# A change to a kernel

A Trainium2 kernel in raw Bass. Each change is traced through the code before it is run; then its result is given, and at the end why.

## The inputs

From the reference program:

~~~python
D_MODEL = 1024
BATCH = 1
SEQ = 1024
DEPTH = 1
N_HEADS = 8
N_KV_HEADS = 2
HEAD_DIM = 64
ATTN_WIDTH = N_HEADS * HEAD_DIM
CONV_CH = D_MODEL - ATTN_WIDTH
N_IDX_HEADS = 8
IDX_DIM = 64
TOPK_MAX = 256
CONV_K = 31
D_FF = 4 * D_MODEL
ROPE_THETA = 500000.0
Q_BLOCK = 128
EPS = 1e-6
SPLITS = (ATTN_WIDTH, N_KV_HEADS * HEAD_DIM, N_KV_HEADS * HEAD_DIM,
          N_IDX_HEADS * IDX_DIM, IDX_DIM, N_IDX_HEADS, 2 * CONV_CH)
D_IN = ATTN_WIDTH + 4 * N_KV_HEADS * HEAD_DIM // 2 + N_IDX_HEADS * IDX_DIM + IDX_DIM + N_IDX_HEADS + 2 * CONV_CH
CHUNK = 64
MIX_WIDTH = D_MODEL
POOL_WIDTH = D_MODEL // 2
POOL_GROUPS = 4
POOL_GROUP_DIM = POOL_WIDTH // POOL_GROUPS
POOL_WINDOWS = (2, 4, 8, 16)
GDN_WIDTH = MIX_WIDTH - POOL_WIDTH
GDN_HEADS = 4
GDN_HEAD_DIM = GDN_WIDTH // GDN_HEADS
CONV_WIDTH = 4
D_FF_2 = 4 * D_MODEL
IN_WIDTH = POOL_WIDTH + 4 * GDN_WIDTH + 2 * GDN_HEADS
_drawn_inputs = setup_inputs
def setup_inputs(seed=0):
    out = dict(first_inputs(seed))
    for name, value in second_inputs(seed + 1).items():
        if name != "x":
            out[name + "_2"] = value
    return out
def setup_inputs(seed=0):
    import zlib
    import numpy as np
    out = dict(_drawn_inputs(seed))
    spreads = {}
    factors = {'b_ada': 3.071,
     'g_mix': 8.0,
     'conv_b': 30.944,
     'conv_norm_g': 23.09,
     'conv_norm_b': 43.07,
     'g_mlp': 5.419,
     'norm_mix_2': 3.5,
     'gdn_norm_2': 22.654,
     'norm_mlp_2': 11.621,
     'norm_final_2': 7.854,
     'pool_scale_2': 3.428}
    for name, (base, spread) in spreads.items():
        noise = np.random.default_rng([zlib.crc32(name.encode()), seed]).standard_normal(out[name].shape)
        drawn = base * np.exp(spread * noise) if base else spread * noise
        out[name] = __import__('jax').numpy.asarray(drawn.astype(out[name].dtype))
    for name, factor in factors.items():
        out[name] = (out[name] * factor).astype(out[name].dtype)
    return out
~~~

## The kernel

This version passes the check below. Parts that the changes do not touch are left out, as marked.

~~~python
from contextlib import ExitStack
import numpy as np
import concourse.bass as bass
from concourse import mybir
ALU = mybir.AluOpType
ACT = mybir.ActivationFunctionType
AX = mybir.AxisListType
F32 = mybir.dt.float32
F32R = mybir.dt.float32r
I32 = mybir.dt.int32
P = 128
S = 1024
D = 1024
NT = S // P
NK = D // P
HALF = 512
DFF = 4 * D
EPS = 1e-6
NH, NKV, HD = 8, 2, 64
# ... lines 20 to 22 left out
ROT = HD // 4
HROT = ROT // 2
# ... lines 25 to 39 left out
IDX_TILES = [t for t in range(NT) if (t + 1) * P > TOPK]
# ... lines 41 to 45 left out
VEC = {}
# ... lines 47 to 50 left out
    VEC[_name] = (_n, _n + _rows)
    _n += _rows
NVEC = _n
def build(nc, a, out):
    with ExitStack() as ctx:
        sems = {}
        def sem(name):
            if name not in sems:
                sems[name] = ctx.enter_context(nc.semaphore(name))
            return sems[name]
        BASE = 16512
        AX_, ARAW, AWHI, AWLO, AH, AU, AC = (BASE + 1024 * n for n in (0, 32, 48, 64, 80, 144, 176))
        def at(name, shape, dt, offset):
            return nc.alloc_sbuf_tensor_at(name, shape, dt, offset=offset).ap()
        K1 = 1024
        x = at("x", [P, NT, D], F32, AX_)
        raw = at("raw", [P, 4, 1024], F32, ARAW)
        w_hi = at("w_hi", [P, 4, 1024], F32R, AWHI)
        w_lo = at("w_lo", [P, 4, 1024], F32R, AWLO)
        h_hi = at("h_hi", [P, NK, S], F32R, AH)
        h_lo = at("h_lo", [P, NK, S], F32R, AH + 32 * K1)
        xn = at("xn", [P, NT, D], F32, AU)
        h_f = at("h_f", [P, NK, S], F32, AH + 32 * K1)
# ... lines 74 to 107 left out
        ident = small("ident", [P, P])
        ones = small("ones", [P, P])
        vec = small("vec", [P, P])
        cw = small("cw", [P, P])
        cw2 = small("cw2", [P, TAPS * 12])
        mod = small("mod", [P, 6 * NK])
        csil = small("csil", [P, NK])
        eps = small("eps", [P, 1])
        zero = small("zero", [P, 1])
        scl = small("scl", [P, 2, NK])
# ... lines 118 to 120 left out
        cosv = small("cosv", [P, NT, HROT])
# ... lines 122 to 144 left out
        AD = off[0]
        tmp2 = at("tmp2", [P, 2, HALF], F32, AD)
# ... lines 147 to 159 left out
        junk = at("junk", [P, 2, D], F32, AD + 4 * K1)
# ... lines 161 to 171 stand in the diff
        zc = at("zc", [P, GH, S], F32, AU + 16 * K1)
# ... lines 173 to 183 left out
        for i, base in enumerate((AH, AH + 32 * K1, AWHI)):
# ... lines 185 to 187 left out
        ps = nc.alloc_psum_tensor("ps", [P, 8, HALF], F32).ap()
        def v3(ap, n):
            return ap.rearrange("p (n m) -> p n m", n=n)
        def vcol(name, i=0):
            return vec[:, VEC[name][0] + i:VEC[name][0] + i + 1]
        def vcols(name):
            return vec[:, VEC[name][0]:VEC[name][1]]
        def kp(name):
# ... lines 196 to 203 stand in the diff
            if kind == "tm":
# ... lines 205 to 209 left out
            else:
                c0 = COL_CU + (j % 2) * CONV_CH + (j // 2) * P
                cu_slot[j] = len(used)
# ... lines 213 to 234 stand in the diff
        assert len(used) == W_FIRST
        raw_in = [sem(f"raw_in{r}") for r in range(4)]
# ... lines 237 to 255 left out
        PAIRED = [("x", 0), ("x", 1), ("z", 0), ("x", 2), ("z", 1), ("x", 3), ("z", 2), ("z", 3)]
# ... lines 257 to 263 stand in the diff
            ch_read.append({"pool": ("pool_u", c + 1), "qkv": ("taps", 3 * (c + 1)), "z": ("z_silu", c + 1)}[kind])
            ch_free.append({"pool": ("pm_out", c + 1), "qkv": ("l2_done", c + 1) if c < 2 * GH else ("conv_silu", c + 1),
# ... lines 266 to 268 left out
        SETS = 3
# ... lines 270 to 309 left out
        PER_CU = len(INDEX) // len(INDEX_CU)
# ... lines 311 to 321 left out
        LN_BANK = (1, 7)
# ... lines 323 to 331 stand in the diff
                n = NH * t + i
                MICRO.append(("scores", t, i))
                if 1 <= t < NT - 1 and i == 4:
                    MICRO.append(("split_q", t + 1, 0))
# ... lines 336 to 343 stand in the diff
                    MICRO.append(("wsplit", WSPLIT_SLOTS[n], 0))
                MICRO.append(("exp", t, i))
                MICRO += [(kind, half, 0) for kind, half in LN_SLOTS.get(n, [])]
                if n:
                    MICRO.append(("values",) + last)
                for ti, at_slots in TOPK_SLOTS.items():
# ... lines 350 to 357 stand in the diff
                if t and i == 1:
                    MICRO.append(("out", t - 1, 0))
# ... lines 360 to 368 left out
        for kind, t, i in MICRO:
            if kind == "scores":
                unit_of[kind, t, i] = len(units)
                units.append(("masked", NH * t + i + 1))
# ... lines 373 to 379 stand in the diff
                    tp_of[t, i, g] = len(tp_free)
                    n_out += 1
# ... lines 382 to 386 left out
            if kind == "out":
# ... lines 388 to 390 left out
                tp_count.append(n_full)
            if kind == "gate":
# ... lines 393 to 402 stand in the diff
        block = ctx.enter_context(nc.Block())
        @block.sync
        def _(sp):
            n = 0
# ... lines 407 to 413 stand in the diff
                with sp.Fori(0, GROUPS) as g:
                    for s in range(8):
                        sp.wait_ge(sem("split_done"), g * 8 + (freed0 + s - 3))
                        if s < 4:
                            dst = v3(raw[:, s, :], NK)
                            src = up[:, :, bass.ds(g * 512 + s * P, P)]
                        else:
                            j, kk = (s - 4) // 2, s % 2
                            dst = v3(raw[:, s - 4, :], 2)
                            src = down[:, :, bass.ds(g * 4 + 2 * kk, 2), j * HALF:(j + 1) * HALF].rearrange("l p k n -> (l p) k n")
                        sp.dma_start(dst, src).then_inc(raw_in[s % 4], 16)
# ... lines 425 to 439 left out
        def _(pool):
# ... lines 441 to 476 left out
            for n, (kind, _, (n1, n2)) in enumerate(slots):
# ... lines 478 to 496 left out
                if m == M_OUT:
# ... lines 498 to 501 left out
                                    ALU.subtract).then_inc(sem("pool_step"), 1)
# ... lines 503 to 510 stand in the diff
                                pool.wait_ge(sem("score_full"), unit_of["scores", t - 2, NH - 1] + 1)
                            g.tensor_tensor(q_hi[:, t % 2], qT[:, :, tok], zero.unsqueeze(2).to_broadcast([P, 4, P]),
                                            ALU.add).then_inc(sem("q_hi"), 1)
# ... lines 514 to 516 left out
                        if kind == "conv":
                            for d, (unit, tap, taps) in enumerate(DIAGS):
                                if t <= CONV_K * unit + tap < i:
# ... lines 520 to 524 left out
                                    for dst, col in zip((diag_hi, diag_lo), cols):
                                        g.tensor_tensor(dst[:, d % 2, 0:taps, :],
# ... lines 527 to 532 stand in the diff
                    split(m, n, n1 * n2)
                m += 1
            def mlp(k, n0, m0, before):
                def slot(g, s):
                    r = s % 4
                    pool.wait_ge(raw_in[r], g * 32 + (16 * (n0 // 4) + 16 * (s // 4 + 1)))
                    g_.tensor_tensor(w_hi[:, r, :], raw[:, r, :], zero.to_broadcast([P, 1024]),
                                     ALU.add).then_inc(sem("w_hi_done"), 1)
                    pool.wait_ge(sem("w_hi_done"), g * 8 + (m0 + s + 1))
# ... lines 542 to 640 left out
                        pool.wait_ge(prep_sem("mm", t), prep_count("mm", t, "turn"))
                        pool.wait_ge(prep_sem("pool", t), prep_count("pool", t, "t0"))
                    else:
                        pool.wait_ge(prep_sem("mm", t), prep_count("mm", t, f"z{l - 1}"))
# ... lines 645 to 651 left out
        def _(act):
# ... lines 653 to 668 left out
            s.activation(sinv, angt[:, 0], ACT.Sin).then_inc(sem("sines"), 1)
            s.activation(angt[:, 1], angt[:, 0], ACT.Sin, scale=0.5).then_inc(sem("sines"), 1)
# ... lines 671 to 683 left out
            def paired_stats(half, i, src_wait):
# ... lines 685 to 692 left out
                if PAIRED[i] == ("z", 3):
# ... lines 694 to 707 stand in the diff
                act.wait_ge(sem("norm_turned"), 2 * NK * k + u + 1)
# ... lines 709 to 717 stand in the diff
                s.activation(pr_qi[:, t, 0:IDX_N], ps[:, t, 0:IDX_N], ACT.Copy).then_inc(sem("tm_out0"), 1)
            for t in range(NT):
                act.wait_ge(sem("tm_full"), NT + t + 1)
                s.activation(pr_qi[:, t, IDX_N:NH * HD], ps[:, t, 0:KI_AT], ACT.Copy).then_inc(sem("tm_out1"), 1)
# ... lines 722 to 728 left out
            def turn(n0, hi, whole):
                for n in range(n0, n0 + 10):
                    act.wait_ge(sem("pr_tp"), n + 1)
                    s.activation(turned(n), ps[:, 4 + n % 4, :], ACT.Copy).then_inc(sem("pr_turned"), 1)
# ... lines 733 to 735 left out
            def relu_step(n):
# ... lines 737 to 741 left out
                s.activation(relu[:, n % 2, 0:w], ps[:, 4 + 2 * (n % 2):6 + 2 * (n % 2), :]
                             .rearrange("p a b -> p (a b)")[:, 0:w], ACT.Relu,
                             scale=HD ** -0.5).then_inc(sem("relu_done"), 1)
# ... lines 745 to 757 left out
            for t in range(NT):
# ... lines 759 to 761 left out
                s.activation(pr_q[:, t, :].rearrange("p (j h d) -> p h j d", h=2, d=HD),
                             ps[:, t, :].rearrange("p (h j d) -> p h j d", h=2, d=HD),
                             ACT.Copy).then_inc(sem("tm_outq"), 1)
            for t in range(NT):
                act.wait_ge(sem("tm_full"), 3 * NT + t + 1)
                s.activation(pr_k[:, t, :], ps[:, t, 0:P], ACT.Copy).then_inc(sem("tm_outk"), 1)
# ... lines 768 to 773 stand in the diff
                s.activation(glu_hi[:, NCC - 1 - c, :], glu[:, NCC - 1 - c, :], ACT.Copy).then_inc(sem("rounded"), 1)
            for kind, t, i in MICRO:
                w = (t + 1) * P
                cols = slice(t * HALF, (t + 1) * HALF)
                if kind == "turn":
                    n = NH * t + i
                    for g in range(t // 4 + 1):
# ... lines 781 to 785 left out
                        s.activation(probT[:, n % 2, 4 * g:4 * g + nb, :], ps[:, 4 + u % 2, 0:nb * P]
                                     .rearrange("p (b q) -> p b q", q=P), ACT.Copy).then_inc(sem("tp_out"), 1)
                if kind == "exp":
# ... lines 789 to 791 left out
                    if i == 0 and t >= 2:
                        act.wait_ge(sem("o_ready"), t - 1)
                    s.activation(prob[:, n % 2, 0:w], prob[:, n % 2, 0:w], ACT.Exp, scale=HD ** -0.5,
                                 bias=snm[:, h:h + 1], accum_out=ssum[:, t % 2, h:h + 1]).then_inc(sem("exp_done"), 1)
                if kind == "out":
                    u = tp_of[t, "o"]
                    act.wait_ge(sem("tp_full"), tp_count[u])
                    s.activation(h_hi[:, 0:4, t * P:(t + 1) * P], ps[:, 4 + u % 2, :].rearrange("p (c q) -> p c q", q=P),
                                 ACT.Copy).then_inc(sem("attn_hi"), 1)
                if kind == "conv":
                    for unit in range(2 * NCC):
                        if t < CONV_K * (unit + 1) <= i:
                            act.wait_ge(sem("tap_used"), CONV_K * (unit + 1))
                            c, half = unit % NCC, unit // NCC
                            s.activation(conv[:, c, half * HALF:(half + 1) * HALF], ps[:, 7, :], ACT.Identity,
                                         bias=vcol("conv_b", c)).then_inc(sem("conv_out"), 1)
# ... lines 808 to 813 left out
                if kind == "ln_scale":
# ... lines 815 to 817 left out
                    s.activation(tmp2[:, 1, :], ps[:, LN_BANK[t], :], ACT.Sqrt, scale=1.0 / CONV_CH,
                                 bias=eps).then_inc(sem("ln_sd"), 1)
# ... lines 820 to 829 left out
                    act.wait_ge(sem("gate_mm"), 2 * t + i + 1)
# ... lines 831 to 896 left out
            def aux_out(i):
# ... lines 898 to 903 left out
                if kind == "qkv" and c < 2 * GH:
                    act.wait_ge(sem("l2_mm"), c + 1)
                    s.activation(y, both, ACT.Sqrt, scale=float(GD) if c < GH else 1.0,
                                 bias=eps2 if c < GH else eps).then_inc(sem("l2_sd"), 1)
            for i in range(len(CH2) + 1):
                if i < len(CH2):
# ... lines 910 to 918 left out
                    if kind == "qkv":
                        s.activation(y, pair(i), ACT.Copy,
                                     scale=cw2[:, 3 * 12 + c:3 * 12 + c + 1]).then_inc(sem("tap0"), 1)
# ... lines 922 to 956 left out
                    act.wait_ge(prep_sem("mm", t), prep_count("mm", t, f"z{l}"))
# ... lines 958 to 961 left out
                    act.wait_ge(prep_sem("mm", t), prep_count("mm", t, "val"))
                    s.activation(b["val"], x1, ACT.Copy).then_inc(prep_sem("act", t), 1)
                    act.wait_ge(prep_sem("mm", t), prep_count("mm", t, "kct"))
# ... lines 965 to 993 left out
        def _(dve):
            v = nc.vector
            chain = [0]
            def link(ins):
                chain[0] += 1
                ins.then_inc(sem("dve_step"), 1)
                dve.wait_ge(sem("dve_step"), chain[0])
# ... lines 1001 to 1010 left out
            dve.wait_ge(sem("rows_in"), 16 * (len(VEC) + 3))
# ... lines 1012 to 1014 left out
            dve.wait_ge(sem("pool_mem"), 3 + HROT)
# ... lines 1016 to 1023 left out
            c3 = 2 * np.pi - c1 - c2
            for cc in (c1, c2, c3):
# ... lines 1026 to 1044 stand in the diff
                link(v.reciprocal(rs[:, ts], sd[:, ts]))
                link(v.tensor_scalar(ss[:, ts], ss[:, ts], EPS, D * EPS * EPS, ALU.mult, ALU.add))
                dve.wait_ge(sem("norm_ss"), paired_ss("z", 4 * half + 3))
                v.tensor_tensor(ss2[:, ts], ss2[:, ts], ss[:, ts], ALU.add).then_inc(sem("norm_v"), 1)
# ... lines 1049 to 1052 left out
            def norm_rest(k, u):
                c, half = u % NK, u // NK
                cols = slice(half * HALF, (half + 1) * HALF)
                dve.wait_ge(sem("norm_f"), 2 * NK * k + u + 1)
# ... lines 1057 to 1072 stand in the diff
                    v.tensor_copy(pr_ki[:, t, r * HD:(r + 1) * HD], ps[:, t, KI_AT:KI_AT + HD]).then_inc(sem("tm_out2"), 1)
                v.tensor_scalar(wi[:, t, :], ps[:, t, WI_AT:WI_AT + NH], NH ** -0.5, None,
# ... lines 1075 to 1150 left out
            rest(1, k_lo, kT, k_hi)
# ... lines 1152 to 1158 stand in the diff
                if kind == "scores":
                    bias = cmask[:, 2 * P - w:2 * P] if t < IDX_TILES[0] else score[t]
# ... lines 1161 to 1166 left out
                    v.tensor_tensor_reduce(prob[:, n % 2, 0:w],
                                           ps[:, 2 * (u % 2):2 * (u % 2) + 2, :]
                                           .rearrange("p a b -> p (a b)")[:, 0:w], bias, 1.0, -3.4e38,
                                           ALU.add, ALU.max, smax[:, h:h + 1]).then_inc(sem("masked"), 1)
# ... lines 1171 to 1185 left out
                if kind == "out":
                    u = tp_of[t, "o"]
                    dve.wait_ge(sem("attn_hi"), t + 1)
# ... lines 1189 to 1206 stand in the diff
                        v.scalar_tensor_tensor(conv[:, c, cols], ps[:, LN_BANK[t], :], -1.0 / CONV_CH, conv[:, c, cols],
                                               ALU.mult, ALU.add).then_inc(sem("ln_cent"), 1)
                if kind == "ln_scale":
# ... lines 1210 to 1214 left out
                    for c in range(NCC):
                        dve.wait_ge(sem("ln_scaled"), NCC * t + c + 1)
                        v.tensor_scalar(conv[:, c, cols], conv[:, c, cols], vcol("conv_norm_g", c),
                                        vcol("conv_norm_b", c), ALU.mult, ALU.add).then_inc(sem("ln_aff"), 1)
                if kind == "ln_silu":
                    for c in range(NCC):
# ... lines 1221 to 1233 stand in the diff
                        v.tensor_tensor(h_lo[:, 4 + c, cols], conv[:, c, cols], h_hi[:, 4 + c, cols].bitcast(F32),
                                        ALU.subtract).then_inc(sem("conv_lo"), 1)
            def mixed1(n):
# ... lines 1237 to 1245 left out
                v.tensor_tensor(tmp2[:, n % 2, :], ps[:, n % 8, :], gate1[:, cols], ALU.mult).then_inc(sem("gated"), 1)
                dve.wait_ge(sem("gated"), n + 1)
                v.tensor_tensor(x[:, t, cols], x[:, t, cols], tmp2[:, n % 2, :], ALU.add).then_inc(sem("x_mixed"), 1)
# ... lines 1249 to 1396 left out
                        dve.wait_ge(prep_sem("mm", t - SETS), prep_count("mm", t - SETS, "kct"))
                    v.tensor_tensor(b["z"], hb(tri), tb(gs["g"][:, t, :]), ALU.mult).then_inc(prep_sem("dve", t), 1)
                if kind == "head_a":
                    dve.wait_ge(prep_sem("mm", t), prep_count("mm", t, "gb"))
# ... lines 1401 to 1405 left out
                    dve.wait_ge(prep_sem("mm", t), prep_count("mm", t, "gram"))
# ... lines 1407 to 1411 left out
                    dve.wait_ge(prep_sem("mm", t), prep_count("mm", t, "kq"))
# ... lines 1413 to 1416 left out
                    dve.wait_ge(prep_sem("mm", t), prep_count("mm", t, "turn"))
                    v.tensor_tensor(b["u"], hb(ident), x1, ALU.subtract).then_inc(prep_sem("dve", t), 1)
                if kind == "level_tu":
                    dve.wait_ge(prep_sem("mm", t), prep_count("mm", t, f"u{l}"))
# ... lines 1421 to 1426 left out
                    dve.wait_ge(prep_sem("mm", t), prep_count("mm", t, "ktp"))
# ... lines 1428 to 1431 left out
                    dve.wait_ge(prep_sem("mm", t), prep_count("mm", t, "vtp"))
# ... lines 1433 to 1488 left out
        def _(pe):
            mm = nc.tensor.matmul
            pe.wait_ge(sem("ident_ready"), 2)
            pe.wait_ge(sem("rows_in"), 16 * (len(VEC) + 3))
            nc.tensor.transpose(ps[:, 0, 0:NVEC], rowsv[0:NVEC, 0, :], ident[0:NVEC, 0:NVEC])
            n = CONV_K * NCC
            nc.tensor.transpose(ps[:, 1, 0:n], rowsv[0:n, 1, :], ident[0:n, 0:n])
            n = TAPS * 12
# ... lines 1497 to 1511 stand in the diff
                    pe.wait_ge(sem("norm_xn"), NT * k + 4 * half + 4)
# ... lines 1513 to 1515 left out
                last.then_inc(sem("norm_turned"), 1)
            def turn_again(k, u0):
                for u in range(u0, u0 + 4):
                    pe.wait_ge(sem("norm_hi"), 2 * NK * k + u - 4 + 1)
                    norm_turn(k, u)
            def cm(m, half, bank, after, full, norm_k=None):
                r = m % 4
                cols = slice(half * HALF, (half + 1) * HALF)
                for k in range(NK):
                    if norm_k is not None:
                        pe.wait_ge(sem("norm_lo"), 2 * NK * norm_k + NK * half + k + 1)
# ... lines 1527 to 1534 left out
            def tm(m, t, k0, width, hi, lo, start, stop, bank=None):
# ... lines 1536 to 1538 left out
                for k in range(2):
                    wh, wl = (w[:, r, 0:2 * width].rearrange("p (k n) -> p k n", k=2)[:, k, :] for w in (w_hi, w_lo))
                    mm(o, hi[:, k0 + k, tok], wh, start=(start and k == 0), stop=False)
                    mm(o, hi[:, k0 + k, tok], wl, start=False, stop=False)
# ... lines 1543 to 1561 stand in the diff
                            pe.wait_ge(sem("glu_ready"), 6)
                        if kk == 0 and j == 2 and t == NT // 2:
# ... lines 1564 to 1571 left out
            def cu(i, after=None):
                c, part = i // 2, i % 2
# ... lines 1574 to 1612 left out
            def index_in(i):
                n0 = PER_CU * (i - 2)
# ... lines 1615 to 1642 left out
            for kind, t, i in MICRO:
# ... lines 1644 to 1683 left out
                if kind == "conv":
                    for k in range(t, i):
# ... lines 1686 to 1697 left out
                        src = slice(PAD + half * HALF + lo - tap, PAD + (half + 1) * HALF - tap)
                        mm(o, diag_hi[:, n % 2, d, :], glu_hi[:, gc, src], start=(tap == 0), stop=False)
# ... lines 1700 to 1711 stand in the diff
                        last = mm(ps[:, LN_BANK[t], :], ones, conv[:, c, t * HALF:(t + 1) * HALF], start=(c == 0),
# ... lines 1713 to 1719 left out
                           stop=(c == NCC - 1)).then_inc(sem("ln_summed"), 1)
# ... lines 1721 to 1729 stand in the diff
                    last = tm(M_OUT + t, i, 2 * t, HALF, h_hi, h_lo, t == 0, False)
# ... lines 1731 to 1762 left out
            def mlp(k, m0, evicted, evicted_all, after_last):
# ... lines 1764 to 1783 left out
                base = 2 * NK * nk
                pe.wait_ge(sem("norm_hi"), base + NK)
# ... lines 1786 to 1794 left out
                    pe.wait_ge(sem("norm_hi"), base + NK + 4 + s + 1)
# ... lines 1796 to 1829 left out
                    pe.wait_ge(sem("norm_hi"), 4 * NK + 4 + 2 * i + 1)
# ... lines 1831 to 1833 left out
            pe.wait_ge(sem("norm_hi"), 5 * NK)
# ... lines 1835 to 1839 left out
            pe.wait_ge(sem("norm_hi"), 6 * NK)
            for i in range(len(CH2) + 1):            pe.wait_ge(sem("norm_lo"), 6 * NK)
# ... lines 1842 to 1886 left out
                    last.then_inc(prep_sem("mm", t), 1)
# ... lines 1888 to 1896 left out
                       stop=True).then_inc(prep_sem("mm", t), 1)
# ... lines 1898 to 1914 left out
                    turns(x0, kc[:, :, tok]).then_inc(prep_sem("mm", t), 1)
                    pe.wait_ge(prep_sem("dve", t), prep_count("dve", t, "u5"))
                    turns(x1, vc[:, :, tok]).then_inc(prep_sem("mm", t), 1)
# ... lines 1918 to 1971 left out
~~~

## The check

Each version is built for the chip and then run in the instruction-level simulator with its race detector on. The run must end, and the outputs must be finite and agree with the reference within bounds. A version can fail by a data race, a semaphore race, a deadlock, NaN or inf, wrong values, a read of memory that it has not written, or a refusal by the build. The simulator fills memory that was never written with NaN and refuses most reads of bytes that still belong to an earlier tile.

## Change 1, to the kernel above

~~~diff
--- before.py
+++ after.py
@@ -161,11 +161,13 @@
         rowsv = at("rowsv", [P, 3, P], F32, AD)
         rowsi = at("rowsi", [NT, P], I32, AD + 2 * K1)
         rowsp = at("rowsp", [NT, P], F32, AD + 3 * K1)
-        angt = at("angt", [P, 4, NT, HROT], F32, AD + 4 * K1)
+        angt = at("angt", [P, 4, NT, HROT], F32, AD + 20 * K1)
         gate2 = at("gate2", [P, D], F32, AD + 12 * K1)
         gate1 = at("gate1", [P, D], F32, AD + 16 * K1)
         frow = at("frow", [P, D], F32, AD + 20 * K1)
-        gdiag = at("gdiag", [P, NK, P], F32, AX_ + 28 * K1)
+        mod_sum = at("mod_sum", [P, 2, D], F32, AD + 12 * K1)
+        gate_sum = [at("gate_sum1", [P, D], F32, AWHI), at("gate_sum2", [P, D], F32, AWLO)]
+        mlp_sum = [at("shift_sum", [P, D], F32, AWHI + 4 * K1), at("scale_sum", [P, D], F32, AWLO + 4 * K1)]
         qc = at("qc", [P, GH, S], F32, AX_)
         kc = at("kc", [P, GH, S], F32, AX_ + 16 * K1)
         vc = at("vc", [P, GH, S], F32, AU)
@@ -196,8 +198,9 @@
             return a[name].rearrange("l (k p) n -> (l p) k n", p=P) if len(a[name].shape) == 3 else a[name]
         w_ada, w_in, w_out = kp("w_ada"), kp("w_in"), kp("w_out")
         slots = []
-        for j in range(2 * NK):
-            slots.append(("ada", w_ada[:, :, j * P:(j + 1) * P], (NK, P)))
+        for part in range(2):
+            for k in range(NK):
+                slots.append(("ada0", w_ada[:, k, part * D:(part + 1) * D], (1, D)))
         IN_ORDER = [("tm", 0), ("tm", 1)] + [("cu", i) for i in range(6)] + [("tm", 2), ("tm", 3), ("cu", 6), ("cu", 7)]
         tm_slot, cu_slot, used = {}, {}, []
         for kind, j in IN_ORDER:
@@ -213,22 +216,26 @@
                 slots.append(("w", w_in[:, :, c0:c0 + P], (NK, P)))
                 used.append(("cm_full", 2 * j + 2))
         M_OUT = len(used)
-        for j in range(2 * NK, 6 * NK):
-            slots.append(("ada", w_ada[:, :, j * P:(j + 1) * P], (NK, P)))
+        for part in range(2, 6):
+            for k in range(NK):
+                slots.append(("ada", w_ada[:, k, part * D:(part + 1) * D], (1, D)))
         for j in (0, 1, 0, 1):
             for kk in range(4):
                 slots.append(("w", w_out[:, 2 * kk:2 * kk + 2, j * HALF:(j + 1) * HALF], (2, HALF)))
         N_FIRST = len(slots)
         assert N_FIRST % 4 == 0
-        nw = nada = 0
+        nw = nada = nada0 = 0
         freed = []
         for kind, _, _ in slots:
             if kind == "w":
                 nw += 1
                 freed.append(("split_done", nw))
+            elif kind == "ada0":
+                nada0 += 1
+                freed.append(("ada0_sum", nada0))
             else:
                 nada += 1
-                freed.append(("ada_done", nada))
+                freed.append(("ada_sum", nada))
         W_FIRST = nw
         for n in range(4):
             used += [("wo_part", 3 * n + kk + 1) for kk in range(3)] + [("wo_full", 4 * (n + 1))]
@@ -257,7 +264,7 @@
         def paired_ss(kind, t):
             return SS_BASE[2] + NT * (t // 4) + PAIRED.index((kind, t % 4)) + 1
         TURN_BANK = {k: [(c % 4) + 4 * half for half in range(2) for c in range(NK)] for k in (1, 3)}
-        TURN_BANK[0] = [u % 8 for u in range(2 * NK)]
+        TURN_BANK[0] = [4 + u % 4 for u in range(2 * NK)]
         TURN_BANK[2] = [c % 4 for c in range(NK)] + [(7, 1, 3, 5)[c % 4] for c in range(NK)]
         ch_read, ch_free = [], []
         for kind, c in CH2:
@@ -323,9 +330,10 @@
         LN_SLOTS = {26: [("ln_mean", 0)], 27: [("ln_square", 0)], 28: [("ln_sum", 0)], 29: [("ln_scale", 0)],
                     30: [("ln_gate", 0)], 31: [("ln_silu", 0)],
                     62: [("ln_mean", 1), ("ln_square", 1)], 63: [("ln_sum", 1), ("ln_scale", 1)]}
-        GATE_SLOTS = {57: [("gdiag", 0, 0)], 58: [("gate", 0, 0), ("gate", 0, 1)],
-                      59: [("gdiag", 1, 0)], 60: [("gate", 1, 0), ("gate", 1, 1)]}
-        WSPLIT_SLOTS = {48: 0, 52: 1}
+        N_ADA = 4 * NK
+        ADA_SLOTS = {8 * i // 5: i for i in range(N_ADA)}
+        GATE_SLOTS = {43: [("modsum", 0, 0)], 57: [("gate", 0, 0), ("gate", 0, 1)], 58: [("gate", 1, 0), ("gate", 1, 1)]}
+        WSPLIT_SLOTS = {60: 0, 62: 1}
         MICRO = [("split_q", 0, 0), ("split_q", 1, 0)]
         for t in range(NT):
             for i in range(NH):
@@ -336,8 +344,8 @@
                 last = (t, i - 1) if i else (t - 1, NH - 1)
                 if n:
                     MICRO.append(("turn",) + last)
-                if n < 4 * NK:
-                    MICRO.append(("ada", n, n + 1))
+                if n in ADA_SLOTS:
+                    MICRO.append(("ada", ADA_SLOTS[n], 0))
                 if taps_by(n + 1) > taps_by(n):
                     MICRO.append(("conv", taps_by(n), taps_by(n + 1)))
                 if n in WSPLIT_SLOTS:
@@ -350,8 +358,6 @@
                     if n in at_slots:
                         done, of = n - at_slots[0], len(at_slots)
                         MICRO += [("topk", ti, r) for r in range(ROUNDS * done // of, ROUNDS * (done + 1) // of)]
-                if n < 4 * NK:
-                    MICRO.append(("ada_out", n, n + 1))
                 MICRO += GATE_SLOTS.get(n, [])
                 if n and i == 0:
                     MICRO.append(("divide", t - 1, 0))
@@ -373,7 +379,7 @@
         tp_of, tp_free = {}, []
         tp_count = []
         tp_last, tp_outs = [], []
-        n_full = n_out = n_ada = 0
+        n_full = n_out = 0
         for kind, t, i in MICRO:
             if kind == "turn":
                 for g in range(t // 4 + 1):
@@ -393,10 +399,9 @@
                 tp_of["gate", t, i] = len(tp_free)
                 tp_free.append(("gate_out", 2 * t + i + 1))
                 tp_count.append(n_full)
-            if kind == "ada":
-                tp_of["ada", t] = len(tp_free)
-                n_ada += 1
-                tp_free.append(("mod_out", n_ada))
+            if kind == "modsum":
+                tp_of["modsum"] = len(tp_free)
+                tp_free.append(("scale_ready", 2))
                 tp_count.append(n_full)
         HEADS = [j + 4 * half for j in range(4) for half in range(2)]
         x_mid = nc.dram_tensor("x_mid", [NT, P, D], F32, kind="Internal").ap()
@@ -407,7 +412,9 @@
             for kind, src, (n1, n2) in slots:
                 if n >= 4:
                     sp.wait_ge(sem(freed[n - 4][0]), freed[n - 4][1])
-                dst = raw[:, n % 4, 0:n1 * n2].rearrange("p (k n) -> p k n", k=n1)
+                dst = raw[:, n % 4, 0:n1 * n2]
+                if n1 > 1:
+                    dst = dst.rearrange("p (k n) -> p k n", k=n1)
                 sp.dma_start(dst, src).then_inc(raw_in[n % 4], 16)
                 n += 1
             def mlp(k, n0, freed0, up, down):
@@ -503,8 +510,25 @@
                     pool.wait_ge(sem("pool_step"), 19 + 2)
                     pool.wait_ge(sem("cm_full"), 4 * NCC)
                     pool.wait_ge(sem("pr_tp"), 20)
+                    for acc in gate_sum:
+                        g.memset(acc, 0.0).then_inc(sem("gate_zero"), 1)
                     for kind, t, i in MICRO:
                         tok = slice(t * P, (t + 1) * P)
+                        if kind == "ada":
+                            part, k = t // NK, t % NK
+                            acc = (gate_sum[0], mlp_sum[0], mlp_sum[1], gate_sum[1])[part]
+                            n_raw = 2 * NK + M_OUT + t
+                            pool.wait_ge(raw_in[n_raw % 4], 16 * (n_raw // 4 + 1))
+                            if k or part in (0, 3):
+                                if k:
+                                    pool.wait_ge(sem("ada_sum"), t)
+                                else:
+                                    pool.wait_ge(sem("gate_bias"), 32)
+                                g.scalar_tensor_tensor(acc, raw[:, n_raw % 4, :], csil[:, k:k + 1], acc, ALU.mult,
+                                                       ALU.add).then_inc(sem("ada_sum"), 1)
+                            else:
+                                g.tensor_scalar(acc, raw[:, n_raw % 4, :], csil[:, k:k + 1], None,
+                                                ALU.mult).then_inc(sem("ada_sum"), 1)
                         if kind == "split_q":
                             pool.wait_ge(sem("pr_turned"), 16 if t < NT // 2 else 20)
                             if t >= 2:
@@ -527,6 +551,8 @@
                                                         ident.unsqueeze(1).to_broadcast([P, taps, P]), col,
                                                         ALU.mult).then_inc(sem("diag_ready"), 1)
                         if kind == "wsplit":
+                            pool.wait_ge(sem("gate_mm"), 4)
+                            pool.wait_ge(sem("scale_ready"), 2)
                             split(M_OUT + t, n + t, 2 * HALF)
                     pool.wait_ge(sem("pv_done"), NH * NT)
                 if m not in (M_OUT, M_OUT + 1):
@@ -694,14 +720,18 @@
                     act.wait_ge(sem("norm_v"), half + 1)
                     s.activation(sd[:, t - 3:t + 1], ss2[:, t - 3:t + 1], ACT.Sqrt, scale=1.0 / D,
                                  bias=zero).then_inc(sem("norm_sd"), 1)
+            def keep(half):
+                for u in range(NK * half, NK * (half + 1)):
+                    act.wait_ge(sem("norm_turned"), u + 1)
+                    s.activation(h_f[:, u % NK, half * HALF:(half + 1) * HALF], ps[:, TURN_BANK[0][u], :],
+                                 ACT.Copy).then_inc(sem("xn_kept"), 1)
             def norm0(scale, bias):
                 for u in range(2 * NK):
-                    c = u % NK
-                    act.wait_ge(sem("norm_turned"), u + 1)
-                    if u >= 2:
-                        act.wait_ge(sem("norm_lo"), u - 1)
-                    s.activation(tmp2[:, u % 2, :], ps[:, u % 8, :], ACT.Identity, scale=scale(c),
-                                 bias=bias(c)).then_inc(sem("norm_f"), 1)
+                    c, cols = u // 2, slice((u % 2) * HALF, (u % 2 + 1) * HALF)
+                    f = h_f[:, c, cols]
+                    s.activation(h_hi[:, c, cols], f, ACT.Identity, scale=scale(c), bias=bias(c)).then_inc(sem("norm_hi"), 1)
+                    act.wait_ge(sem("norm_hi"), u + 1)
+                    s.activation(f, f, ACT.Identity, scale=scale(c), bias=bias(c)).then_inc(sem("norm_f"), 1)
             def norm_unit(k, u, scale, bias):
                 c, half = u % NK, u // NK
                 cols = slice(half * HALF, (half + 1) * HALF)
@@ -709,9 +739,11 @@
                 src = ps[:, TURN_BANK[k][u], :]
                 s.activation(h_f[:, c, cols], src, ACT.Identity, scale=scale(c), bias=bias(c)).then_inc(sem("norm_f"), 1)
                 s.activation(h_hi[:, c, cols], src, ACT.Identity, scale=scale(c), bias=bias(c)).then_inc(sem("norm_hi"), 1)
-            act.wait_ge(sem("scale_ready"), 1)
             for half in range(2):
                 stats(0, half, lambda e, t: e.wait_ge(sem(f"x_in{t // 4}"), 64))
+                keep(half)
+            act.wait_ge(sem("xn_kept"), 2 * NK)
+            act.wait_ge(sem("scale_ready"), 1)
             norm0(lambda c: scl[:, 0, c:c + 1], lambda c: mod[:, c:c + 1])
             for t in range(NT):
                 act.wait_ge(sem("tm_full"), t + 1)
@@ -768,6 +800,9 @@
                 s.activation(vtok[:, t, :], ps[:, t, P:2 * P], ACT.Copy).then_inc(sem("tm_outk"), 1)
             sigmoids(3)
             turn(10, k_hi, kT)
+            act.wait_ge(sem("gate_zero"), 2)
+            for acc, part in zip(gate_sum, (2, 5)):
+                act.dma_start(acc[0:1, :], a["b_ada"][:, part * D:(part + 1) * D]).then_inc(sem("gate_bias"), 16)
             act.wait_ge(sem("cm_full"), 4 * NCC)
             for c in range(NCC):
                 act.wait_ge(sem("glu_ready"), 2 * NCC + 1)
@@ -1026,19 +1061,33 @@
                 link(v.scalar_tensor_tensor(angt[:, 0], angt[:, 1], -cc, angt[:, 0], ALU.mult, ALU.add))
             v.tensor_scalar(angt[:, 0], angt[:, 0], 3.1415925, -3.1415925, ALU.min,
                             ALU.max).then_inc(sem("angle_ready"), 1)
-            dve.wait_ge(sem("sines"), 2)
-            link(v.tensor_tensor(cosv, angt[:, 1], angt[:, 1], ALU.mult))
-            link(v.tensor_scalar(cosv, cosv, -2.0, 1.0, ALU.mult, ALU.add))
-            dve.wait_ge(sem("ada_done"), 2 * NK)
-            link(v.tensor_tensor(mod[:, 0:2 * NK], ps[:, 4, 0:2 * NK], vec[:, VEC["b_ada"][0]:VEC["b_ada"][0] + 2 * NK], ALU.add))
-            v.scalar_tensor_tensor(scl[:, 0, :], mod[:, NK:2 * NK], 1.0, vcols("g_mix"), ALU.add,
-                                   ALU.mult).then_inc(sem("scale_ready"), 1)
             def inverse(q, half):
                 ts = slice(4 * half, 4 * half + 4)
                 dve.wait_ge(sem("norm_sd"), SD_BASE[q] + half + 1)
                 link(v.reciprocal(rs[:, ts], sd[:, ts]))
                 for t in range(4 * half, 4 * half + 4):
                     v.tensor_scalar(xn[:, t, :], x[:, t, :], rs[:, t:t + 1], None, ALU.mult).then_inc(sem("norm_xn"), 1)
+            def ada0(n0, n1):
+                for n in range(n0, n1):
+                    part, k = n // NK, n % NK
+                    dve.wait_ge(raw_in[n % 4], 16 * (n // 4 + 1))
+                    if k:
+                        dve.wait_ge(sem("ada0_sum"), n)
+                        v.scalar_tensor_tensor(mod_sum[:, part, :], raw[:, n % 4, :], csil[:, k:k + 1], mod_sum[:, part, :],
+                                               ALU.mult, ALU.add).then_inc(sem("ada0_sum"), 1)
+                    else:
+                        v.tensor_scalar(mod_sum[:, part, :], raw[:, n % 4, :], csil[:, k:k + 1], None,
+                                        ALU.mult).then_inc(sem("ada0_sum"), 1)
+            dve.wait_ge(sem("csil_ready"), 1)
+            ada0(0, 4)
+            inverse(0, 0)
+            ada0(4, 10)
+            inverse(0, 1)
+            ada0(10, 16)
+            dve.wait_ge(sem("mod_mm"), 1)
+            link(v.tensor_tensor(mod[:, 0:2 * NK], ps[:, 3, 0:2 * NK], vec[:, VEC["b_ada"][0]:VEC["b_ada"][0] + 2 * NK], ALU.add))
+            v.scalar_tensor_tensor(scl[:, 0, :], mod[:, NK:2 * NK], 1.0, vcols("g_mix"), ALU.add,
+                                   ALU.mult).then_inc(sem("scale_ready"), 1)
             def paired_inverse(half):
                 ts = slice(4 * half, 4 * half + 4)
                 dve.wait_ge(sem("norm_sd"), SD_BASE[2] + 2 * half + 1)
@@ -1057,16 +1106,14 @@
                 dve.wait_ge(sem("norm_hi"), 2 * NK * k + u + 1)
                 v.tensor_tensor(h_lo[:, c, cols], h_f[:, c, cols], h_hi[:, c, cols].bitcast(F32),
                                 ALU.subtract).then_inc(sem("norm_lo"), 1)
-            for half in range(2):
-                inverse(0, half)
             for u in range(2 * NK):
-                c, half = u % NK, u // NK
-                cols = slice(half * HALF, (half + 1) * HALF)
+                c, cols = u // 2, slice((u % 2) * HALF, (u % 2 + 1) * HALF)
                 dve.wait_ge(sem("norm_f"), u + 1)
-                v.tensor_copy(h_hi[:, c, cols], tmp2[:, u % 2, :]).then_inc(sem("norm_hi"), 1)
-                dve.wait_ge(sem("norm_hi"), u + 1)
-                v.tensor_tensor(h_lo[:, c, cols], tmp2[:, u % 2, :], h_hi[:, c, cols].bitcast(F32),
+                v.tensor_tensor(h_lo[:, c, cols], h_f[:, c, cols], h_hi[:, c, cols].bitcast(F32),
                                 ALU.subtract).then_inc(sem("norm_lo"), 1)
+            dve.wait_ge(sem("sines"), 2)
+            link(v.tensor_tensor(cosv, angt[:, 1], angt[:, 1], ALU.mult))
+            link(v.tensor_scalar(cosv, cosv, -2.0, 1.0, ALU.mult, ALU.add))
             for t in range(NT):
                 dve.wait_ge(sem("tm_out1"), t + 1)
                 for r in range(2):
@@ -1152,7 +1199,6 @@
             for c in range(NCC):
                 gc = NCC - 1 - c
                 rest(2 + c, glu_lo[:, gc, :], glu[:, gc, :], glu_hi[:, gc, :])
-            nmod = 0
             for kind, t, i in MICRO:
                 w = (t + 1) * P
                 cols = slice(t * HALF, (t + 1) * HALF)
@@ -1189,18 +1235,13 @@
                     v.tensor_tensor(h_lo[:, 0:4, t * P:(t + 1) * P], v3(ps[:, 4 + u % 2, :], 4),
                                     h_hi[:, 0:4, t * P:(t + 1) * P].bitcast(F32),
                                     ALU.subtract).then_inc(sem("attn_lo"), 1)
-                if kind == "ada_out":
-                    u = tp_of["ada", t]
-                    m0 = 2 * NK + t
-                    dve.wait_ge(sem("ada_done"), 2 * NK + i)
-                    v.tensor_tensor(mod[:, m0:2 * NK + i], ps[:, 4 + u % 2, 0:i - t],
-                                    vec[:, VEC["b_ada"][0] + m0:VEC["b_ada"][0] + 2 * NK + i],
-                                    ALU.add).then_inc(sem("mod_out"), 1)
-                    nmod += 1
-                    if i == 4 * NK:
-                        dve.wait_ge(sem("mod_out"), nmod)
-                        v.scalar_tensor_tensor(scl[:, 1, :], mod[:, 4 * NK:5 * NK], 1.0, vcols("g_mlp"), ALU.add,
-                                               ALU.mult).then_inc(sem("scale_ready"), 1)
+                if kind == "modsum":
+                    dve.wait_ge(sem("mod_mm"), 2)
+                    m0 = VEC["b_ada"][0]
+                    link(v.tensor_tensor(mod[:, 3 * NK:5 * NK], ps[:, 4 + tp_of["modsum"] % 2, 0:2 * NK],
+                                         vec[:, m0 + 3 * NK:m0 + 5 * NK], ALU.add))
+                    v.scalar_tensor_tensor(scl[:, 1, :], mod[:, 4 * NK:5 * NK], 1.0, vcols("g_mlp"), ALU.add,
+                                           ALU.mult).then_inc(sem("scale_ready"), 1)
                 if kind == "ln_mean":
                     dve.wait_ge(sem("ln_mean"), t + 1)
                     for c in range(NCC):
@@ -1221,13 +1262,6 @@
                         dve.wait_ge(sem("ln_sig"), NCC * t + c + 1)
                         v.tensor_tensor(conv[:, c, cols], conv[:, c, cols], squares[:, c, :],
                                         ALU.mult).then_inc(sem("ln_silu"), 1)
-                if kind == "gdiag":
-                    base = (2 * NK, 5 * NK)[t]
-                    for c in range(NK):
-                        if t:
-                            dve.wait_ge(sem("gate_mm"), 1 + c // 4)
-                        v.tensor_scalar(gdiag[:, c, :], ident, mod[:, base + c:base + c + 1], None,
-                                        ALU.mult).then_inc(sem("gdiag_ready"), 1)
                 if kind == "ln_lo":
                     for c in range(NCC):
                         dve.wait_ge(sem("conv_hi"), NCC * t + c + 1)
@@ -1497,15 +1531,12 @@
             nc.tensor.transpose(ps[:, 2, 0:n], rowsv[0:n, 2, :], ident[0:n, 0:n]).then_inc(sem("rows_tp"), 1)
             pe.wait_ge(sem("rowsp_ready"), 1)
             nc.tensor.transpose(ps[:, 3, 0:NT], rowsp, ident[0:NT, 0:NT]).then_inc(sem("rows_tp"), 1)
-            def ada(n, j, out_col):
-                pe.wait_ge(raw_in[n % 4], 16 * (n // 4 + 1))
-                wt = v3(raw[:, n % 4, :], NK)
-                for k in range(NK):
-                    last = mm(out_col, wt[:, k, :], csil[:, k:k + 1], start=(k == 0), stop=(k == NK - 1))
-                last.then_inc(sem("ada_done"), 1)
-            pe.wait_ge(sem("csil_ready"), 1)
-            for j in range(2 * NK):
-                ada(j, j, ps[:, 4, j:j + 1])
+            def mod_cols(o, sums):
+                for part in range(2):
+                    for c in range(NK):
+                        last = mm(o[:, NK * part + c:NK * part + c + 1], sums[part][:, c * P:(c + 1) * P], ones[:, 0:1],
+                                  start=True, stop=True)
+                last.then_inc(sem("mod_mm"), 1)
             def norm_turn(k, u):
                 c, half = u % NK, u // NK
                 if c == 0:
@@ -1543,19 +1574,19 @@
                     last = mm(o, lo[:, k0 + k, tok], wh, start=False, stop=(stop and k == 1))
                 return last
             for u in range(2 * NK):
-                if u >= 8:
-                    pe.wait_ge(sem("norm_f"), u - 7)
+                if u >= 4:
+                    pe.wait_ge(sem("xn_kept"), u - 3)
                 norm_turn(0, u)
+            pe.wait_ge(sem("ada0_sum"), 2 * NK)
+            mod_cols(ps[:, 3, :], [mod_sum[:, part, :] for part in range(2)])
             def tm_in(j):
                 width = TM_COLS[j][1]
                 for kk in range(4):
                     m = tm_slot[j] + kk
                     pe.wait_ge(sem("split_done"), m + 1)
                     for t in range(NT):
-                        if j == 0 and t % 4 == 0:
-                            pe.wait_ge(sem("norm_lo"), NK * (t // 4) + 2 * kk + 2)
-                            if kk == 0:
-                                pe.wait_ge(sem("norm_f"), 2 * NK)
+                        if j == 0 and t == 0:
+                            pe.wait_ge(sem("norm_lo"), 4 * kk + 4)
                         if kk == 0 and j == 1:
                             pe.wait_ge(sem("tm_out0"), t + 1)
                         if kk == 0 and j == 2 and t == 0:
@@ -1700,12 +1731,11 @@
                         mm(o, diag_hi[:, n % 2, d, :], glu_lo[:, gc, src], start=False, stop=False)
                         mm(o, diag_lo[:, n % 2, d, :], glu_hi[:, gc, src], start=False,
                            stop=(tap == CONV_K - 1)).then_inc(sem("tap_used"), 1)
-                if kind == "ada":
-                    u = tp_of["ada", t]
-                    if u >= 2:
-                        pe.wait_ge(sem(tp_free[u - 2][0]), tp_free[u - 2][1])
-                    for j in range(t, i):
-                        ada(2 * NK + M_OUT + j, j, ps[:, 4 + u % 2, j - t:j - t + 1])
+                if kind == "modsum":
+                    u = tp_of["modsum"]
+                    pe.wait_ge(sem(tp_free[u - 2][0]), tp_free[u - 2][1])
+                    pe.wait_ge(sem("ada_sum"), 3 * NK)
+                    mod_cols(ps[:, 4 + u % 2, :], mlp_sum)
                 if kind == "ln_mean":
                     pe.wait_ge(sem("conv_out"), NCC * (t + 1))
                     for c in range(NCC):
@@ -1721,9 +1751,8 @@
                 if kind == "gate":
                     u = tp_of["gate", t, i]
                     pe.wait_ge(sem(tp_free[u - 2][0]), tp_free[u - 2][1])
-                    pe.wait_ge(sem("gdiag_ready"), NK * (t + 1))
-                    mm(ps[:, 4 + u % 2, :], ones, gdiag[:, 4 * i:4 * i + 4, :].rearrange("p a b -> p (a b)"),
-                       start=True, stop=True).then_inc(sem("gate_mm"), 1)
+                    pe.wait_ge(sem("ada_sum"), N_ADA if t else NK)
+                    mm(ps[:, 4 + u % 2, :], ones, gate_sum[t][:, i * HALF:(i + 1) * HALF], start=True, stop=True).then_inc(sem("gate_mm"), 1)
                 if kind == "mixed":
                     pe.wait_ge(sem("split_done"), M_OUT + t + 1)
                     pe.wait_ge(sem("attn_lo"), i + 1)
~~~

### Trace

1. Hunks, in order.
- Buffers: `angt` moves from AD+4K to AD+20K. `gdiag` goes. `mod_sum` (AD+12K, 8 KiB), `gate_sum` (AWHI, AWLO) and `mlp_sum` (AWHI+4K, AWLO+4K) arrive.
- Slots: ada weights become row blocks `[P, 1024]`, kinds `ada0` and `ada`, with frees `ada0_sum` and `ada_sum`.
- `TURN_BANK[0]` becomes 4..7. Schedules `ADA_SLOTS`, `GATE_SLOTS`, `WSPLIT_SLOTS` change, and `modsum` joins the tp units.
- SP: 2-D destination when n1 is 1.
- Pool: memsets, `ada` accumulation, two waits before `wsplit`.
- ACT: `keep`, a new `norm0`, two bias DMAs.
- DVE: `ada0`, moved `cosv`, new `norm_lo` loop, `modsum`; `ada_out` and `gdiag` removed.
- PE: `mod_cols`, `xn_kept` waits, new `norm_lo` waits, gate matmul from `gate_sum`.

2. Slot counts. Old: 16 ada, 24 w, 32 ada, 16 w = 88. New: 2·8 ada0, M_OUT = 4·4+8 = 24 w, 4·8 ada, 16 w = 88. So `N_FIRST`, `raw_in` parity and the later `n0` are unchanged. `n_raw = 2 * NK + M_OUT + t` is 40+t, which is the first `ada` slot. W_FIRST = 40 matches `used`. The pool loop's filter on kind is left out; nothing can be said of it beyond the `if kind == "w"` style printed elsewhere.

3. SP ring. Slot 4 waits `ada0_sum` 1, slot 16 waits 13, slot 20 waits `split_done` 1, slot 40 waits `split_done` 21, slot 44 waits `ada_sum` 1, slot 72 waits `ada_sum` 29. Each raw buffer is refilled only after its reader, which had waited for the full 16-step count. The Trainium skill's DMA page warns against two DMAs in flight on one semaphore; here `raw_in[r]` has one in flight at a time.

4. DVE `ada0`. n=0: `tensor_scalar` writes part 0. n=1: waits raw_in[1] ≥ 16 and `ada0_sum` ≥ 1. n=8: k=0, starts part 1 with no earlier data needed. n=15: waits raw_in[3] ≥ 64 and `ada0_sum` ≥ 15. Each read of `mod_sum` has a semaphore after its write, as the Vector page demands for a same-engine read after write. `csil` is covered by `csil_ready`.

5. Could the start deadlock? ACT runs stats half 0, then `keep(0)` waits `norm_turned` 1..8. PE needs `norm_xn` 4 from `inverse(0, 0)`, which needs `norm_sd` and DVE past `ada0(0, 4)`, which needs only SP's first four loads. PE u=4 waits `xn_kept` 1, u=8 waits 5 plus `norm_xn` 8, u=15 waits 12. DVE reaches `inverse(0, 1)` after slots 4..9, freed by itself. ACT then needs `scale_ready` 1, from `mod_mm` 1, from PE after its turns. No arrow returns.

6. PSUM at the start. Turns use banks 4..7, and u rewrites the bank of u-4 after `xn_kept` u-3. `mod_cols` writes `ps[:, 3, 0:16]`, where `rowsp` was transposed. PE waits `ada0_sum` 16, posted by DVE after the angle work that uses that transpose, so DVE's reads have ended. DVE reads bank 3 after `mod_mm` 1. The first `tm` writes banks 0..7 after `norm_lo` 4, which follows `norm_f`, ACT's `xn_kept` 16 and DVE's `scale_ready`. Closed.

7. Matmul values: sums[:, cP:(c+1)P] as stationary and `ones[:, 0:1]` as moving give the partition sum in column layout, equal to W^T csil. Each is a single group with start and stop; the PSUM page says a start clears bits and not data, so earlier columns survive.

8. `norm0`. `h_f` and `h_lo` share AH+32K. ACT reads f into `h_hi`, waits `norm_hi` u+1, rewrites f in place, posts `norm_f`. DVE subtracts in place after `norm_f` u+1. `keep` writes of f are all finished by the `xn_kept` 16 wait. Order is c=u//2, so `tm_in` kk needs c=2kk and 2kk+1, u up to 4kk+3: `norm_lo` 4kk+4, and 16 at kk=3. Totals of `norm_hi`, `norm_f`, `norm_lo` stay at 16, so the later bases hold.

9. `angt` and `cosv`. `angt` takes 4·8·8·4 = 1024 bytes at AD+20K. `junk` is AD+4K..12K, `mod_sum` 12K..20K, `frow` belongs to later work. So `angt` survives until `cosv` reads it. Suspicion: could a rotation on another engine read `cosv` early, since `tm_full` now proves only `norm_lo` 16? Work that waits `tm_out2`, or anything DVE posts later, is ordered, because DVE writes `cosv` before its `tm_out1` loop; q and k tiles come after PE's `glu_ready` waits, also DVE. The index rotation's waits are left out, so this stays a residual risk.

10. Pool accumulators. `gate_sum` overlays w_hi and w_lo slot 0, `mlp_sum` slot 1. The memsets follow `cm_full` 16, the last first-phase weight reader by IN_ORDER. ACT waits `gate_zero` 2, then loads the bias rows into partition 0, two increments making `gate_bias` 32. t=0 and t=24 wait 32; t=8 and t=16 start fresh with `tensor_scalar`; others wait `ada_sum` t. `csil` reaches Pool through the ACT that issued the bias DMAs. Operands are fp32 SBUF, so no PSUM reaches Pool. That Pool takes `scalar_tensor_tensor` the Trainium skill does not say.

11. Does ACT's `gate_zero` wait block Pool? Pool needs `pr_tp` 20 and `cm_full` 16. ACT's `turn(10, ...)` and `sigmoids(3)` precede the wait, so their evacuations are issued. ACT's later part needs `cm_full` 16 itself and then `glu_ready` 9. No cycle shows.

12. Attention schedule. `8 * i // 5`: 0, 1, 3, 4, 6, ..., i=23 at 36, i=31 at 49, all distinct. `modsum` at 43 needs `ada_sum` 24; gate 0 at 57 needs 8; gate 1 at 58 needs 32; none looks ahead. `tp_free` gets ("scale_ready", 2), posted by DVE after reading the bank, so the second next unit is guarded; `tp_count` keeps the length of `tp_free`. DVE waits `mod_mm` 2. Parts map 2→gate_sum[0], 3→shift, 4→scale, 5→gate_sum[1], and `scl[:, 1]` uses 4NK..5NK.

13. Overwriting by `wsplit`. At 60 and 62 slots M_OUT and M_OUT+1 (r=0, 1) replace all four sums. Pool waits `gate_mm` 4 and `scale_ready` 2. PE issues the gates at 57 and 58, so both waits can be met. The old `gdiag_ready`, `mod_out`, `ada_done` waits in the printed code went with their increments.

14. Gate value: partition 0 adds the bias, zero elsewhere, and `ones` spreads the partition sum to all rows, for columns i·512. `gate1` and `gate2` overlay `mod_sum`, dead since `mod_mm` 1. Whether some left-out attention buffer lies in AWHI or AWLO during slots 0..59 cannot be read here.

15. Weighing. No printed line gives a fault. The residue is the left-out rotation waits on `cosv`, left-out aliases of AWHI, and Pool's acceptance of the fused op. The riskiest new access is Pool's accumulation in the weight buffers, closed by `pool.wait_ge(sem("cm_full"), 4 * NCC)` before and `pool.wait_ge(sem("gate_mm"), 4)` after. The forecast is a pass.

Verdict before the run: it passes the check (chance of passing: 74 in 100).

### Result

The version was refused by the build.

~~~text
ValueError: I-858: Engine Pool is invalid for TensorScalarPtr instruction. Must be DVE. A scalar_tensor_tensor runs only on the Vector engine (DVE), and the compiler refuses the program. Use nc.vector.scalar_tensor_tensor
  line 1998, in kernel: build(nc, aps, out)
  line 446, in build: @block.gpsimd
  line 527, in _: g.scalar_tensor_tensor(acc, raw[:, n_raw % 4, :], csil[:, k:k + 1], acc, ALU.mult,
~~~

## Trying a fix

The build stops in the Pool block (line 446) at line 527, the added `g.scalar_tensor_tensor(acc, raw[:, n_raw % 4, :], csil[:, k:k + 1], acc, ALU.mult,`. I-858 says that Pool is invalid for TensorScalarPtr and that this fused form belongs to DVE. Steps 10 and 15 left that acceptance open. The line is first traced at `t = 0`, through `part in (0, 3)`. The neighbouring `g.tensor_scalar` takes the same pointer `csil[:, k:k + 1]`.

A repair on Pool can form product and sum from instructions that Pool already takes: `tensor_tensor` with a broadcast column, as in the `w_hi` and diagonal lines. The product can replace the raw block, which SP refills only after `ada_sum`, and the add must wait for it. Moving the sums to DVE would disturb its attention order.

~~~diff
--- before.py
+++ after.py
@@ -525,8 +525,11 @@
                                 else:
                                     pool.wait_ge(sem("gate_bias"), 32)
-                                g.scalar_tensor_tensor(acc, raw[:, n_raw % 4, :], csil[:, k:k + 1], acc, ALU.mult,
-                                                       ALU.add).then_inc(sem("ada_sum"), 1)
+                                g.tensor_tensor(raw[:, n_raw % 4, :], raw[:, n_raw % 4, :],
+                                                csil[:, k:k + 1].to_broadcast([P, D]),
+                                                ALU.mult).then_inc(sem("ada_prod"), 1)
+                                pool.wait_ge(sem("ada_prod"), t + 1 - min(part, 2))
+                                g.tensor_tensor(acc, raw[:, n_raw % 4, :], acc, ALU.add).then_inc(sem("ada_sum"), 1)
                             else:
-                                g.tensor_scalar(acc, raw[:, n_raw % 4, :], csil[:, k:k + 1], None,
+                                g.tensor_tensor(acc, raw[:, n_raw % 4, :], csil[:, k:k + 1].to_broadcast([P, D]),
                                                 ALU.mult).then_inc(sem("ada_sum"), 1)
                         if kind == "split_q":
~~~

Both pointer forms in the `ada` branch are gone, and no buffer is added. `ada_prod` skips `t = 8` and `t = 16`, so its target is `t + 1` less 0, 1, 2, 2 for parts 0 to 3, ending at 30. `ada_sum` still ends at 32 and frees each raw block after its add. The risk is one more semaphore and, more likely, a fault in the large change that the refusal hid: a left-out alias of the weight buffers or an early reader of `cosv`. A pass remains likelier. Chance of passing: 69 in 100.

The patched version passed the check.

The run confirms that the build takes `tensor_tensor` with a broadcast `csil` column on Pool, and that `ada_prod` holds back each add; the patched version was not run on a chip. The patch cures the fault and keeps the change's sums on Pool. It gives up the fused form: 30 of the 32 blocks now take two instructions and a wait. The replaced `g.tensor_scalar` was not tested alone.

## Why change 1 failed

The deciding rule comes from the build's message: a `scalar_tensor_tensor` runs on the Vector engine alone. It is a rule of which engine takes which instruction, so no semaphore or buffer bears on it, and the simulator never starts. Before the change these products and sums were TensorE matmuls in `def ada(n, j, out_col)`, and Pool had no part in them.

On a chip. The build refuses this version, so no program exists and nothing reaches a chip.

The trace in hindsight. Step 10 reached the line and let it go with "That Pool takes `scalar_tensor_tensor`" left unsettled, and step 15 listed it only as residue. Its sentence "No printed line gives a fault" is false, since the refused line is printed in the diff. The printed code gave a hint: every printed `scalar_tensor_tensor` before the change is called on DVE's `v`, while the arithmetic calls printed for Pool are `tensor_tensor`, also where a column is needed: the diagonals multiply by `col` that way. A fused form that no printed line had issued on Pool deserved real weight as a refusal.

Steps 6 and 9 rest in part on lines that are left out: DVE's read of bank 3, and the waits before the rotations. Neither bears on the refusal, and the patched version passed with both places untouched.

To carry over. When a change puts an instruction on Pool that the printed kernel issues only on the Vector engine, as with `scalar_tensor_tensor` here, check first that the engine accepts that instruction, and count an unsettled answer as a build risk.
